# A change to a kernel

A Trainium2 kernel in raw Bass. Each change is traced through the code before it is run; then its result is given, and at the end why.

## The inputs

From the reference program:

~~~python
D_MODEL = 1024
BATCH = 1
SEQ = 512
DEPTH = 2
D_MIX = D_MODEL
HG_HEADS = 4
HG_DK = 128
HG_DV = 128
HG_W = HG_HEADS * HG_DV
HG_CHUNK = 64
NSA_HEADS = 8
NSA_KV_HEADS = 2
NSA_DH = 64
NSA_G = NSA_HEADS // NSA_KV_HEADS
NSA_W = NSA_HEADS * NSA_DH
KV_W = NSA_KV_HEADS * NSA_DH
CMP_BLOCK = 32
CMP_STRIDE = 16
CMP_HIDDEN = 128
SLC_BLOCK = 64
SLC_TOPK = 16
SLC_Q_BLOCK = 64
WINDOW = 512
Q_BLOCK = 128
FORCE_SCORE = 1e4
ROPE_THETA = 500000.0
ROPE_DIM = NSA_DH // 4
PLE_DIM = 256
RMS_EPS = 1e-6
IN_SPLITS = (HG_W,) * 5 + (NSA_W,) + (KV_W,) * 6 + (3 * NSA_HEADS, NSA_W)
IN_COLS = 5 * HG_W + NSA_W + 6 * KV_W + 3 * NSA_HEADS + NSA_W
N_MIXERS = 3
MEM_LEN = 256
DA_HEADS = 8
DA_HEAD_DIM = 64
DA_QBLOCK = 128
ROPE_THETA_2 = 10000.0
POOL_WINDOWS = (2, 4, 8, 16)
POOL_GROUPS = len(POOL_WINDOWS)
POOL_GROUP_DIM = D_MODEL // POOL_GROUPS
RET_HEADS = 4
RET_QK_DIM = D_MODEL // RET_HEADS
RET_V_DIM = 2 * RET_QK_DIM
RET_CHUNK = 128
XA_HEADS = 4
D_FF = 2816
LN_EPS = 1e-5
def setup_inputs(seed=0):
    out = dict(first_inputs(seed))
    for name, value in second_inputs(seed + 1).items():
        if name != "x":
            out[name + "_2"] = value
    return out
def setup_inputs(seed=0):
    import zlib
    import numpy as np
    out = dict(_drawn_inputs(seed))
    spreads = {}
    factors = {'norm_g': 2.875,
     'hgrn_onorm_g': 6.525,
     'nsa_qnorm_g': 8.0,
     'nsa_knorm_g': 8.0,
     'cmp_pe': 6.379,
     'ple_norm_g': 7.566,
     'da_lam_k_2': 2.735,
     'da_subln_g_2': 23.909,
     'pool_b_2': 4.067,
     'pool_scale_2': 25.389}
    for name, (base, spread) in spreads.items():
        noise = np.random.default_rng([zlib.crc32(name.encode()), seed]).standard_normal(out[name].shape)
        drawn = base * np.exp(spread * noise) if base else spread * noise
        out[name] = __import__('jax').numpy.asarray(drawn.astype(out[name].dtype))
    for name, factor in factors.items():
        out[name] = (out[name] * factor).astype(out[name].dtype)
    return out
~~~

## The kernel

This version passes the check below. Parts that the changes do not touch are left out, as marked.

~~~python
from contextlib import ExitStack
import numpy as np
import concourse.bass as bass
from concourse import mybir
P = 128
T = 512
TT = T // P
D = 1024
KC = D // P
DEPTH = 2
NF = 22
MEM = 256
# ... lines 13 to 28 left out
RING = 4
TAIL = 3
RMS_EPS = 1e-6
LN_EPS = 1e-5
ALPHA = (2 * DEPTH) ** 0.25
# ... lines 34 to 50 left out
CC, NCONST = columns([("mean", P), ("ident", P), ("block", P), ("e64", 32), ("e128", 32), ("rot", P)])
COUNTS = {
    "sumsq": dict(sq=KC, s2=KC - 2),
    "rms": dict(stat=1, act_stat=1, var=1, v=KC, xh=KC, xl=KC),
    "ln": dict(stat=2, act_stat=2, var=1, v=KC, xh=KC, xl=KC, hn=KC),
    "split": dict(xh=KC, xl=KC),
    "front": dict(slab=36, prod=36, took=2, ev_a=ACT_TOOK[-1], ev_v=DVE_TOOK[-1], kk=8, blocks=32, cmp_p=5, cmp_a=5,
                  cmp_v=3, lvl_k=4 * (LEVELS - 2), lvl_v=4 * LEVELS, lvl_p=4 * LEVELS, lbs=2, ax=12, hpv=4, ob=4,
# ... lines 59 to 68 stand in the diff
    "da_norm": dict(gst=8, gsq=8, gvar=1, gact=1, grs=1, gbc=8, gused=8),
    "xa_project": dict(slab=24, prod=16, took=10),
    "xa": dict(qk=16, ex=16, mx=16, pn=16, tr=16, pt=16, pv=4, oe=8),
    "xa_rest": dict(slab=8, prod=4, took=4),
    "pool": dict(slab=16, prod=12, took=6, pl=KC, plp=4, plz=KC, ple=KC, r=KC, sq=KC, s2=KC - 2),
    "split_memory": dict(msplit=2),
}
def plan():
    order = [("sumsq", 0, 0)]
    for l in range(DEPTH):
        order += [("rms", l, 0), ("front", l, 0), ("nsa", l, 0), ("split", l, 0), ("w_out", l, 0),
# ... lines 80 to 92 left out
    for kind, layer, which in order:
        add = dict(COUNTS[kind])
# ... lines 95 to 104 left out
        before = stages[-1]["kind"] if stages else None
        stages.append(dict(kind=kind, layer=layer, which=which, before=before, pooled=before == "pool",
                           own_sq=before in ("sumsq", "pg", "pool"), **now))
# ... lines 108 to 110 left out
class Steps:
    def __init__(self, eng, sem):
        self.eng, self.sem, self.n, self.reg = eng, sem, 0, None
    def __call__(self, ins):
        ins.then_inc(self.sem, 1)
# ... lines 116 to 128 left out
def program(nc, x_t, slabs, prm1, prm2, consts, rope, masks, cmp_tab, spread, causal, w1, pp_w, p_t,
            pool_w, mem_t, positions, out):
    f32, f32r, bf16, i32 = mybir.dt.float32, mybir.dt.float32r, mybir.dt.bfloat16, mybir.dt.int32
    A, F, AX = mybir.AluOpType, mybir.ActivationFunctionType, mybir.AxisListType.X
    stages, total = plan()
    n_slabs = total["slab"]
    assert n_slabs == slabs.shape[0] and n_slabs % 4 == 0, (n_slabs, slabs.shape)
    ctx = ExitStack()
    with ctx:
# ... lines 138 to 156 left out
        sq = keep("sq", [P, 2, T])
        s12 = keep("s12", [P, 2, T])
        s1, s2 = s12[:, 0, :], s12[:, 1, :]
# ... lines 160 to 174 left out
        xh, xl = keep("xh", [P, KC, T], f32r), keep("xl", [P, KC, T], f32r)
# ... lines 176 to 225 left out
        bank = [ctx.enter_context(nc.psum_tensor(f"bank{i}", [P, T], f32)) for i in range(8)]
        mean_m = cst[:, CC["mean"]:CC["mean"] + P]
# ... lines 228 to 240 left out
            return 0 if j % 2 == 0 else 6
        def stat_banks(st):
            if st["pooled"]:
                return bank[2][:], bank[3][:], bank[6][:]
            if st["kind"] == "ln":
# ... lines 246 to 253 stand in the diff
            m = 2 ** (lv - 2)
            nb = T // (2 * m)
            tot = proj[:, HF + hd, :] if m == 1 else (tot_a if lv % 2 else tot_b)[:, hd, 0:2 * nb]
            q = proj[:, HQ + hd, :].rearrange("p (b two m) -> p b two m", two=2, m=m)[:, :, 1, :]
            k = hk[:, hd, :].rearrange("p (b two m) -> p b two m", two=2, m=m)[:, :, 0, :]
# ... lines 259 to 264 left out
        w_high, w_low = sem("w_high"), sem("w_low")
        prod = sem("prod")
        took_a, took_v = sem("took_a"), sem("took_v")
# ... lines 268 to 272 left out
        S = {k: sem("s_" + k) for k in total if k not in ("slab", "prod", "took")}
# ... lines 274 to 276 left out
        def _(sp):
# ... lines 278 to 284 left out
            with sp.Fori(1, n_slabs // RING) as i:
                for n in range(RING):
                    sp.wait_ge(w_low, i * RING + (n - RING + 1))
# ... lines 288 to 295 left out
        def _(pool):
            def low(n, i=None):
                pool.wait_ge(w_high, n + 1 if i is None else i * RING + (n + 1))
                nc.gpsimd.tensor_tensor(wl[:, n % RING, :], raw[:, n % RING, :], wh[:, n % RING, :], A.subtract
                                        ).then_inc(w_low, 1)
            def lows(first, count):
                with pool.Fori(0, count // RING) as i:
                    for n in range(RING):
                        low(first + n, i)
                for n in range(count // RING * RING, count):
                    low(first + n)
            def norm(st):
                for c in range(KC):
                    pool.wait_ge(S["xh"], st["xh"] + c + 1)
                    if st["kind"] == "ln":
# ... lines 311 to 316 stand in the diff
                for c in range(1, KC):
                    nc.gpsimd.tensor_tensor(h[:, c, :], h[:, c, :], s1, A.subtract).then_inc(centred, 1)
            def cosines(st, n, ready, x, table):
                for j in range(n):
# ... lines 321 to 324 left out
                    nc.gpsimd.tensor_tensor(sq[:, j % 2, :], x(j), table[:, 0, :], A.mult).then_inc(S["xcos"], 1)
# ... lines 326 to 372 left out
            lows(0, RING)
            for st, after in zip(stages, stages[1:] + [total]):
                if st["kind"] in ("rms", "ln") and after["xh"] > st["xh"]:
                    norm(st)
                elif st is stages[-1]:
                    centre_last(st)
                elif st["kind"] == "front":
                    front(st)
                elif st["kind"] == "nsa":
                    nsa(st)
# ... lines 383 to 388 stand in the diff
        def _(pe):
            def passes(dst, high_l, low_l, high_r, low_r, first, last):
                w = dst.shape[1]
                cut = w // 2 if w == T else w
                parts = [slice(a, a + cut) for a in range(0, w, cut)]
                for n, c in enumerate(parts):
                    nc.tensor.matmul(dst[:, c], high_l, high_r[:, c], start=first and n == 0, stop=False)
                for c in parts:
                    nc.tensor.matmul(dst[:, c], high_l, low_r[:, c], start=False, stop=False)
                for n, c in enumerate(parts):
                    out = nc.tensor.matmul(dst[:, c], low_l, high_r[:, c], start=False,
                                           stop=last and n == len(parts) - 1)
                return out
            def tile_of(n, j):
                return wh[:, n % RING, j * P:(j + 1) * P], wl[:, n % RING, j * P:(j + 1) * P]
# ... lines 404 to 412 left out
            def pair(slab, kind, act_h, act_l, w, high_in=None, low_in=None):
                banks = [bank[2 * kind + o][:, 0:w] for o in range(2)]
                for k in range(KC if low_in is None else KC + 1):
                    if low_in is None:
                        if high_in is not None:
                            high_in(k)
                        for o in range(2):
                            a, b = tile_of(slab + o, k)
                            last = passes(banks[o], a, b, act_h[:, k, :], act_l[:, k, :], k == 0, k == KC - 1)
                        continue
                    if k < KC:
                        high_in(k)
                        for o in range(2):
                            a, b = tile_of(slab + o, k)
                            part(banks[o], ((a, act_h[:, k, :]), (b, act_h[:, k, :])), k == 0, False)
                    if k:
                        low_in(k - 1)
                        for o in range(2):
                            a, _ = tile_of(slab + o, k - 1)
                            last = part(banks[o], ((a, act_l[:, k - 1, :]),), False, k == KC)
                return last
            def products(st, slab, ticket, step, pairs, split_base, act_h=xh, act_l=xl, w=T, resumed=False):
                if not resumed:
                    pe.wait_ge(took_a, ticket)
                    pe.wait_ge(took_v, ticket)
                def high_in(k):
                    pe.wait_ge(S["xh"], split_base + k + 1)
                def low_in(k):
                    pe.wait_ge(S["xl"], split_base + k + 1)
                def two(i):
                    for j in range(2):
                        pe.wait_ge(w_low, i * 4 + (slab + 2 * j + 2))
                        if ticket + j > 0:
                            pe.wait_ge(took_a, i * 2 + (ticket + j - 1))
                            pe.wait_ge(took_v, i * 2 + (ticket + j - 1))
                        two_steps = (high_in, low_in) if split_base is not None and j == 0 else ()
                        pair(slab + 2 * j, j, act_h, act_l, w, *two_steps).then_inc(prod, 1)
                if pairs == 2:
                    two(0)
                else:
                    with pe.Fori(0, pairs // 2) as i:
                        two(i)
            def token_major(slab, ticket, banks, act_h, act_l, tiles, w, split_base):
                pe.wait_ge(took_a, ticket)
                pe.wait_ge(took_v, ticket)
                for s in range(4):
                    pe.wait_ge(w_low, slab + s + 1)
# ... lines 460 to 463 left out
                    for c, low in steps:
                        if split_base is not None:
                            pe.wait_ge(S["xl" if low else "xh"], split_base + c + 1)
                        k = c % 2
                        b_h, b_l = wh[:, n, k * 512:k * 512 + w], wl[:, n, k * 512:k * 512 + w]
                        for t in range(tiles):
                            ts = slice(t * P, (t + 1) * P)
                            terms = ((act_l[:, c, ts], b_h),) if low else ((act_h[:, c, ts], b_h), (act_h[:, c, ts], b_l))
                            last = part(bank[banks + t][:, 0:w], terms, c == 0 and not low, c == KC - 1 and low)
                    last.then_inc(prod, 1)
            def rms(st):
                if st["pooled"]:
                    return
                b_mean, b_sq, _ = stat_banks(st)
                if st["kind"] == "ln":
                    pe.wait_ge(S["s1"], st["s1"])
                    nc.tensor.matmul(b_mean, mean_m, s1, start=True, stop=False)
# ... lines 481 to 492 stand in the diff
                    pe.wait_ge(side_in, 16 * (3 + 3 * st["layer"]))
# ... lines 494 to 500 stand in the diff
                    pe.wait_ge(S["sq"], st["sq"] - (1 if st["own_sq"] and o == 0 else 0))
                    if o and st["took"]:
                        pe.wait_ge(took_a, st["took"])
                    last = nc.tensor.matmul(b_sq, mean_m, sq[:, o, :], start=False, stop=(o == 1))
                last.then_inc(S["stat"], 1)
            def front(st):
                token_major(st["slab"], st["took"], 4, xh, xl, TT, T, st["xl"] - KC)
                token_major(st["slab"] + 4, st["took"], 0, xh, xl, TT, VG, None)
                chunk0 = st["slab"] + 8
                def chunk(j, ks):
                    if ks[0] == 0:
                        pe.wait_ge(w_low, chunk0 + j + 1)
                        if j == 0:
                            pe.wait_ge(took_a, st["took"] + 1)
                            pe.wait_ge(took_v, st["took"] + 1)
# ... lines 516 to 588 left out
                pe.wait_ge(took_a, st["took"] + 2)
                pe.wait_ge(took_v, st["took"] + 2)
# ... lines 591 to 677 left out
            def nsa(st):
# ... lines 679 to 722 left out
                for u in range(UNITS):
# ... lines 724 to 735 left out
                        turn(u, i)
                    if u:
                        values_unit(u - 1)
                    if more:
                        score_step(u + 1, 2)
# ... lines 741 to 747 stand in the diff
                                            pin[:, k, :], start=(k == 0), stop=(k == 1))
                return last
            def pg(st):
                pe.wait_ge(took_a, st["took"])
                pe.wait_ge(took_v, st["took"])
                for o in range(2):
                    embed(1, o)
                for j in range(4):
                    pe.wait_ge(w_low, st["slab"] + 2 * j + 2)
                    if j >= 2:
                        pe.wait_ge(took_v, st["took"] + j - 1)
                        pe.wait_ge(took_a, st["took"] + j - 1)
                    two_steps = (lambda k: pe.wait_ge(S["xh"], st["xh"] - KC + k + 1),
                                 lambda k: pe.wait_ge(S["xl"], st["xl"] - KC + k + 1)) if j == 0 else ()
# ... lines 762 to 771 left out
            def ffn_out(st):
                def one(slab, k_h, k_l, first):
                    for o in (4, 5, 6, 7, 0, 1, 2, 3):
                        if first and o < 4 and o % 2 == 0:
                            pe.wait_ge(took_a, st["took"] - 1 + o // 2)
                            pe.wait_ge(took_v, st["took"] - 1 + o // 2)
                        a, b = tile_of(slab, o)
                        last = passes(bank[o][:], a, b, k_h, k_l, first, False)
                    last.then_inc(prod, 1)
                for k in range(TAIL):
                    pe.wait_ge(w_low, st["slab"] + k + 1)
                    pe.wait_ge(S["hl"], st["hl"] - NF + k + 1)
                    one(st["slab"] + k, hh[:, k, :], hl[:, k, :], k == 0)
                with pe.Fori(0, (NF - 2 * TAIL) // 4) as i:
                    for n in range(TAIL, TAIL + 4):
                        pe.wait_ge(w_low, i * 4 + (st["slab"] + n + 1))
                        pe.wait_ge(S["hl"], i * 4 + (st["hl"] - NF + n + 1))
                        one(st["slab"] + n, flat(hh[:, bass.ds(i * 4 + n, 1), :]), flat(hl[:, bass.ds(i * 4 + n, 1), :]),
                            False)
                pe.wait_ge(w_low, st["slab"] + NF)
                pe.wait_ge(S["hl"], st["hl"])
                for o in range(KC):
# ... lines 794 to 800 stand in the diff
                pe.wait_ge(took_v, st["took"])
                for j in range(KC):
                    pe.wait_ge(w_low, st["slab"] + 2 * j + 2)
                    if j >= 2:
                        pe.wait_ge(S["rin"], st["rin"] + 2 * (j - 2) + 2)
                        pe.wait_ge(S["rcp"], st["rcp"] + 2 * (j - 2) + 2)
                    steps = (lambda k: pe.wait_ge(S["xh"], st["xh"] - KC + k + 1),
                             lambda k: pe.wait_ge(S["xl"], st["xl"] - KC + k + 1)) if j == 0 else ()
                    pair(st["slab"] + 2 * j, j % 2, xh, xl, T, *steps).then_inc(prod, 1)
                token_major(st["slab"] + 16, st["took"], 4, xh, xl, TT, T, None)
                pe.wait_ge(S["rin"], st["rin"] + 16)
                pe.wait_ge(S["rcp"], st["rcp"] + 16)
                token_major(st["slab"] + 20, st["took"], 0, xh, xl, TT, T, None)
            def da(st):
                pe.wait_ge(took_a, st["took"])
                pe.wait_ge(took_v, st["took"])
                pe.wait_ge(S["dp_v"], st["dp_v"])
                nc.tensor.matmul(bank[6][:, 0:2], mean_m, lam[:, 0:2], start=True, stop=True).then_inc(S["dp_p"], 1)
# ... lines 819 to 873 left out
            def xa(st):
                tiles_left = 0 if st["layer"] else 2
                pe.wait_ge(took_a, st["took"] - tiles_left)
                pe.wait_ge(took_v, st["took"] - tiles_left)
# ... lines 878 to 906 left out
            def pool_mix(st):
                pe.wait_ge(S["msplit"], st["msplit"])
                pe.wait_ge(took_a, st["took"])
                pe.wait_ge(took_v, st["took"])
                def keys_pair(j):
                    pe.wait_ge(w_low, st["slab"] + 2 * j + 2)
                    if j >= 2:
                        pe.wait_ge(took_a, st["took"] + j - 1)
                        pe.wait_ge(took_v, st["took"] + j - 1)
                    pair(st["slab"] + 2 * j, j % 2, mh, ml, MEM).then_inc(prod, 1)
# ... lines 917 to 930 left out
                pe.wait_ge(took_a, st["took"] + 3)
                pe.wait_ge(took_v, st["took"] + 3)
# ... lines 933 to 935 left out
                pe.wait_ge(took_a, st["took"] + 4)
                pe.wait_ge(took_v, st["took"] + 4)
                def statistics(c):
                    pe.wait_ge(S["r"], st["r"] + c + 1)
                    first = nc.tensor.matmul(bank[2][:], mean_m, h[:, c, :], start=(c == 0), stop=(c == KC - 1))
                    pe.wait_ge(S["sq"], st["sq"] + c + 1)
                    second = nc.tensor.matmul(bank[3][:], mean_m, sq[:, c % 2, :], start=(c == 0), stop=(c == KC - 1))
                    if c == KC - 1:
                        first.then_inc(S["stat"], 1)
                        second.then_inc(S["stat"], 1)
                    elif c < KC - 2:
                        second.then_inc(S["s2"], 1)
# ... lines 948 to 968 left out
        def _(act):
            step = Steps(act, act_steps)
            table = nc.scalar.preload_act_table
            def high(n, slab=None):
                if isinstance(n, int):
                    if n >= n_slabs:
                        return
                    act.wait_ge(raw_in[n % RING], 16 * (n // RING + 1))
                    slot = n % RING
                else:
                    i, at = n
                    act.wait_ge(raw_in[at % RING], i * 16 + 16 * (at // RING + 1))
                    slot = at % RING
                nc.scalar.copy(wh[:, slot, :], raw[:, slot, :]).then_inc(w_high, 1)
            def squares(st, c):
                act.wait_ge(S["r"], st["r"] + c + 1)
                if c >= 2:
                    act.wait_ge(S["s2"], st["s2"] + c - 1)
                nc.scalar.activation(sq[:, c % 2, :], h[:, c, :], F.Square).then_inc(S["sq"], 1)
            def sumsq(st):
                for c in range(KC):
                    act.wait_ge(x_in[c], 16)
                    if c >= 2:
                        act.wait_ge(S["s2"], st["s2"] + c - 1)
                    nc.scalar.activation(sq[:, c % 2, :], h[:, c, :], F.Square).then_inc(S["sq"], 1)
            def pair_squares(st, j):
                for c in (2 * j, 2 * j + 1):
                    if c % 2:
# ... lines 997 to 1006 stand in the diff
                high(st["slab"] + 2 * j + RING + 1)
                for o in range(2):
                    nc.scalar.copy(xk[:, 2 * j + o, :], bank[2 * (j % 2) + o][:, 0:MEM]).then_inc(took_v if o else took_a, 1)
            def norm(st):
                last_one = st["kind"] == "ln" and (st["layer"], st["which"]) == (1, 3)
                b_mean, b_var, b_y = stat_banks(st)
                act.wait_ge(S["stat"], st["stat"] + 1)
                if (st["kind"], st["layer"], st["which"]) == ("ln", 0, 0):
                    act.dma_start(dpos[:], positions.broadcast_to([P, T])).then_inc(block2_in, 16)
                    act.dma_start(dspr[:], spread).then_inc(block2_in, 16)
# ... lines 1017 to 1025 stand in the diff
                    act.wait_ge(S["v"], st["v"] + c + 1)
                    v = tb[:, c % 2, :]
                    if st["kind"] == "rms":
                        nc.scalar.copy(xh[:, c, :], v).then_inc(S["xh"], 1)
                    else:
                        b = par(COL2, "ln_b", (st["layer"] * 4 + st["which"]) * KC + c)
                        if last_one:
                            nc.scalar.activation(h[:, c, :], v, F.Identity, bias=b).then_inc(final, 1)
                        elif (st["layer"], st["which"]) == (1, 0):
                            nc.scalar.activation(h[:, c, :], v, F.Identity, bias=b).then_inc(S["hn"], 1)
                        else:
                            nc.scalar.activation(xh[:, c, :], v, F.Identity, bias=b).then_inc(S["xh"], 1)
                            nc.scalar.activation(h[:, c, :], v, F.Identity, bias=b).then_inc(S["hn"], 1)
            def split(st):
                if st["which"] == 0:
                    act.wait_ge(S["pv"], st["pv"] - 1)
                    for c in range(KC):
# ... lines 1043 to 1046 left out
                        nc.scalar.copy(xh[:, c, :], proj[:, (HGO if c < 4 else NZ - 4) + c, :]).then_inc(S["xh"], 1)
                elif st["which"] == 1:
                    for c in range(KC):
                        act.wait_ge(S["r"], st["r"] - KC + c + 1)
                        nc.scalar.copy(xh[:, c, :], h[:, c, :]).then_inc(S["xh"], 1)
# ... lines 1052 to 1054 left out
                else:
                    for c in range(KC):
                        act.wait_ge(S["oe"], st["oe"] - KC + c + 1)
                        nc.scalar.copy(xh[:, c, :], xq[:, c, :]).then_inc(S["xh"], 1)
            def copy_pairs(st, slab, ticket, step0, pairs, dst, w=T):
                def two(i):
                    for j in range(2):
                        act.wait_ge(prod, i * 2 + (step0 + j + 1))
                        high((i, slab + 2 * j + RING))
                        high((i, slab + 2 * j + RING + 1))
                        nc.scalar.copy(flat(dst[:, bass.ds(i * 4 + 2 * j, 1), :]), bank[2 * j][:, 0:w]
                                       ).then_inc(took_a, 1)
                with act.Fori(0, pairs // 2) as i:
                    two(i)
            def copy_tiles(slab, step0, banks, tiles, dst, w):
                for s in range(4):
                    act.wait_ge(prod, step0 + s + 1)
# ... lines 1072 to 1076 left out
                last.then_inc(took_a, 1)
            def front(st):
                act.wait_ge(S["xl"], st["xl"])
                act.wait_ge(S["v"], st["v"])
                act.dma_start(w1v[:], w1[st["layer"], 1]).then_inc(side_in, 16)
                copy_tiles(st["slab"], st["prod"], 4, TT, vt[:], T)
                copy_tiles(st["slab"] + 4, st["prod"] + 4, 0, TT, vgt[:], VG)
# ... lines 1084 to 1110 left out
                def square(at, j, ap):
                    if j >= 2:
                        act.wait_ge(S["gst"], st["gst"] + at + j - 1)
                    nc.scalar.activation(sq[:, j % 2, :], ap, F.Square).then_inc(S["gsq"], 1)
# ... lines 1115 to 1204 left out
                nc.scalar.activation(tb[0:16, 0, :], s2[0:16, :], F.Abs_reciprocal_sqrt).then_inc(S["gact"], 1)
# ... lines 1206 to 1212 left out
            def group_rstd(st):
                table(F.Abs_reciprocal_sqrt)
                act.wait_ge(S["gvar"], st["gvar"] + 1)
                nc.scalar.activation(sg[0:16, 0, :], s2[0:16, :], F.Abs_reciprocal_sqrt).then_inc(S["gact"], 1)
            def group_squares(st, chunks):
                for j, ap in enumerate(chunks):
                    if j >= 2:
                        act.wait_ge(S["gst"], st["gst"] + j - 1)
                    nc.scalar.activation(sq[:, j % 2, :], ap, F.Square).then_inc(S["gsq"], 1)
# ... lines 1222 to 1268 left out
            def w_out(st):
                table(F.Abs_reciprocal_sqrt)
                for j in range(4):
                    act.wait_ge(prod, st["prod"] + j + 1)
                    high(st["slab"] + 2 * j + RING)
# ... lines 1274 to 1280 stand in the diff
                    if j < 3:
                        act.wait_ge(prod, st["prod"] + j + 1)
                        high(st["slab"] + 2 * j + RING)
                        high(st["slab"] + 2 * j + RING + 1)
                    else:
                        act.wait_ge(S["gates"], st["gates"] + 1)
                    if j:
                        act.wait_ge(took_v, st["took"] + j)
                    step(nc.scalar.activation(sg[:, 0, :], bank[gates_home(j)][:], F.Sigmoid))
                    nc.scalar.activation(sg[:, 1, :], bank[gates_home(j) + 1][:], F.Sigmoid).then_inc(took_a, 1)
                    if st["layer"] == 0:
                        if j == 3:
                            table(F.Abs_reciprocal_sqrt)
                            high(st["slab"] + 2 * j + RING)
# ... lines 1295 to 1301 left out
            def ffn_in(st):
                table(F.Silu)
                def two(i):
                    for j in range(2):
                        act.wait_ge(prod, i * 2 + (st["prod"] + j + 1))
                        nc.scalar.activation(sg[:, j, :], bank[2 * j][:], F.Silu).then_inc(took_a, 1)
                        high((i, st["slab"] + 2 * j + RING))
                        high((i, st["slab"] + 2 * j + RING + 1))
                        act.wait_ge(took_v, i * 2 + (st["took"] + j + 1))
                        nc.scalar.copy(flat(hh[:, bass.ds(i * 2 + j, 1), :]), tb[:, j, :]).then_inc(S["hh"], 1)
                with act.Fori(0, NF // 2) as i:
                    two(i)
            def ffn_out(st):
                table(F.Abs_reciprocal_sqrt)
                with act.Fori(0, (NF - 2 * TAIL) // 4) as i:
                    for n in range(4):
                        act.wait_ge(prod, i * 4 + (st["prod"] + n + 1))
                        high((i, st["slab"] + n + RING))
                for k in range(NF - 2 * TAIL, NF - TAIL):
                    act.wait_ge(prod, st["prod"] + k + 1)
# ... lines 1322 to 1331 stand in the diff
                nc.scalar.activation(drop[:, 1, :], tb[:, 0, :], F.Sin).then_inc(S["dp_a"], 1)
                act.wait_ge(S["dp_v"], st["dp_v"] + 3)
                nc.scalar.activation(drop[:, 0, :], tb[:, 1, :], F.Sin).then_inc(S["dp_a"], 1)
            def da_project(st):
# ... lines 1336 to 1352 left out
                    copy_tiles(st["slab"] + 16 + 4 * half, st["prod"] + 8 + 4 * half, 4 - 4 * half, TT,
                               dv[:, :, 512 * half:512 * half + 512], T)
# ... lines 1355 to 1394 left out
            def da_norm(st):
# ... lines 1396 to 1398 left out
                for c in range(KC):
                    act.wait_ge(S["gused"], st["gused"] + c + 1)
                    nc.scalar.copy(xh[:, c, :], dq[:, c, :]).then_inc(S["xh"], 1)
# ... lines 1402 to 1405 left out
                    copy_tiles(st["slab"] + 16 + 4 * half, st["prod"] + 8 + 4 * half, 4 + 2 * half, MT,
                               xv[:, :, 512 * half:512 * half + 512], T)
            def xa(st):
                table(F.Exp)
                def one(u, t):
                    exp(st, u, t, 1.0 / 16, xpa[:, u % 2, t, :], MEM)
# ... lines 1412 to 1422 left out
            def pool_mix(st):
# ... lines 1424 to 1454 left out
                def values_half(half):
                    for t in range(MT):
                        nc.scalar.copy(xv[:, t, half * T:half * T + T], bank[4 + t][:]).then_inc(took_v if t else took_a, 1)
# ... lines 1458 to 1483 left out
            does = dict(rms=norm, ln=norm, split=split, front=front, nsa=nsa, w_out=w_out, pg=pg, ffn_in=ffn_in,
                        ffn_out=ffn_out, da_prep=da_prep, da_project=da_project, da=da, da_norm=da_norm,
                        xa_project=xa_project, xa=xa, pool=pool_mix, xa_rest=xa_rest, split_memory=split_memory)
            for st in stages[1:]:
                if st["kind"] in does:
                    if st["kind"] == "ln" and (st["layer"], st["which"]) == (1, 0):
                        act.dma_start(pside[:], pool_w).then_inc(side_in, 16)
                    does[st["kind"]](st)
        @blk.vector
        def _(dve):
            step = Steps(dve, dve_steps)
            V = nc.vector
            def newton(y, var, tmp, dst):
# ... lines 1497 to 1513 stand in the diff
                dve.wait_ge(S["xh"], st["xh"] + c + 1)
                V.tensor_tensor(xl[:, c, :], src, xh[:, c, :], A.subtract).then_inc(S["xl"], 1)
                dve.wait_ge(S["xl"], st["xl"] + c + 1)
            def norm(st):
                ln = st["kind"] == "ln"
                last_one = ln and (st["layer"], st["which"]) == (1, 3)
                unsplit = ln and (st["layer"], st["which"]) == (1, 0)
                var, (b_mean, b_var, b_y) = sq[:, 0, :], stat_banks(st)
                if ln:
                    if (st["layer"], st["which"]) == (0, 0):
                        dve.wait_ge(side_in, 16 * 7)
                    eps = LN_EPS * (4 if st["which"] in (0, 3) else 1)
                    dve.wait_ge(S["act_stat"], st["act_stat"] + 1)
                    if last_one:
                        V.tensor_copy(s1, b_mean).then_inc(mean_kept, 1)
                    dve.wait_ge(S["stat"], st["stat"] + 2)
                    step(V.tensor_tensor(b_var, b_var, sg[:, 0, :], A.subtract))
                    V.tensor_scalar(var, b_var, 0.0, eps, A.max, A.add).then_inc(S["var"], 1)
                    step(V.tensor_tensor(sg[:, 0, :], h[:, 0, :], b_mean, A.subtract))
                    dve.wait_ge(S["act_stat"], st["act_stat"] + 2)
                else:
                    dve.wait_ge(S["stat"], st["stat"] + 1)
                    V.tensor_scalar(var, b_var, RMS_EPS, None, A.add).then_inc(S["var"], 1)
# ... lines 1537 to 1541 left out
                for c in range(KC):
# ... lines 1543 to 1551 left out
                    else:
                        g = par(COL1, "norm_g" if st["which"] == 0 else "ple_g", st["layer"] * KC + c)
                        src = h[:, c, :]
                        if c >= 2:
                            dve.wait_ge(S["xl"], st["xl"] + c - 1)
# ... lines 1557 to 1561 left out
                elif not last_one:
                    dve.wait_ge(S["xl"], st["xl"] + KC)
# ... lines 1564 to 1566 left out
            def copy_pairs(step0, pairs, dst, w=T):
                with dve.Fori(0, pairs // 2) as i:
                    for j in range(2):
                        dve.wait_ge(prod, i * 2 + (step0 + j + 1))
                        V.tensor_copy(flat(dst[:, bass.ds(i * 4 + 2 * j + 1, 1), :]), bank[2 * j + 1][:, 0:w]
                                      ).then_inc(took_v, 1)
            def copy_tiles(step0, banks, tiles, dst, w):
                dve.wait_ge(prod, step0 + 4)
# ... lines 1575 to 1578 left out
                last.then_inc(took_v, 1)
            def group_rstd(st, n, eps):
                dve.wait_ge(S["gst"], st["gst"] + n)
                V.tensor_scalar(s2[0:16, :], bank[0][0:16, :], eps, None, A.add).then_inc(S["gvar"], 1)
                dve.wait_ge(S["gvar"], st["gvar"] + 1)
                dve.wait_ge(S["gact"], st["gact"] + 1)
                newton(sg[0:16, 0, :], s2[0:16, :], sg[0:16, 1, :], s1[0:16, :]).then_inc(S["grs"], 1)
            def front(st):
                copy_tiles(st["prod"], 4, TT, vt[:], T)
                copy_tiles(st["prod"] + 4, 0, TT, vgt[:], VG)
# ... lines 1589 to 1591 left out
                def rows_var(nth, n):
                    dve.wait_ge(S["gst"], st["gst"] + n)
                    V.tensor_scalar(s2[0:16, :], bank[6][0:16, :], RMS_EPS, None, A.add).then_inc(S["gvar"], 1)
                def rows_rstd(nth, w):
                    dve.wait_ge(S["gvar"], st["gvar"] + nth + 1)
                    dve.wait_ge(S["gact"], st["gact"] + nth + 1)
                    newton(w[0:16, 0, :], s2[0:16, :], w[0:16, 1, :], s1[0:16, :]).then_inc(S["grs"], 1)
# ... lines 1599 to 1664 left out
                def turn(j):
# ... lines 1666 to 1669 left out
                    if j < 4:
                        V.tensor_tensor(proj[:, HQ + j, :], x, m, A.add).then_inc(S["roped"], 1)
# ... lines 1672 to 1719 left out
            def nsa(st):
# ... lines 1721 to 1757 left out
                for u in range(UNITS):
                    peaks(u + 1, 0)
                    weigh(u, 2)
                    peaks(u + 1, 1)
                    weigh(u + 1, 0)
                    peaks(u + 1, 2)
                    weigh(u + 1, 1)
# ... lines 1765 to 1810 stand in the diff
                        if st["layer"]:
                            for c in range(KC - 2):
                                lower(st, c, h[:, c, :])
                        dve.wait_ge(prod, st["prod"] + 4)
                    step(V.tensor_tensor(tb[:, 0, :], sg[:, 0, :], bank[embed_home(j)][:], A.mult))
                    V.tensor_tensor(tb[:, 1, :], sg[:, 1, :], bank[embed_home(j) + 1][:], A.mult).then_inc(took_v, 1)
                    dve.wait_ge(took_v, st["took"] + j + 1)
                    for o in range(2):
                        c = 2 * j + o
                        V.tensor_tensor(h[:, c, :], h[:, c, :], tb[:, o, :], A.add).then_inc(S["r"], 1)
                    if st["layer"]:
                        dve.wait_ge(S["r"], st["r"] + 2 * j + 2)
                        continue
                    for o in range(2):
                        add_squares(st, 2 * j + o, S["sq"], st["sq"] + 2 * j + o + 1)
            def ffn_in(st):
                with dve.Fori(0, NF // 2) as i:
                    for j in range(2):
                        dve.wait_ge(took_a, i * 2 + (st["took"] + j + 1))
                        V.tensor_tensor(tb[:, j, :], sg[:, j, :], bank[2 * j + 1][:], A.mult).then_inc(took_v, 1)
# ... lines 1831 to 1856 left out
            def da_project(st):
# ... lines 1858 to 1863 left out
                def roped(j, o):
# ... lines 1865 to 1867 left out
                    V.tensor_tensor(home(c), home(c), turning(j, o), A.add).then_inc(S["roped"], 1)
# ... lines 1869 to 1877 left out
                    copy_tiles(st["prod"] + 8 + 4 * half, 4 - 4 * half, TT, dv[:, :, 512 * half:512 * half + 512], T)
            def da(st):
# ... lines 1880 to 1889 left out
                def mix(u, i):
# ... lines 1891 to 1901 left out
                    for t in STEPS[i]:
                        e, p0, p1 = entry(t, 1), da_cols(u, 0, t), da_cols(u, 1, t)
                        V.scalar_tensor_tensor(out=p1, in0=p1, scalar=small[:, 3, u % 2, e:e + 1], in1=p0, op0=A.mult,
                                               op1=A.add).then_inc(S["pn"], 1)
# ... lines 1906 to 1934 left out
                    copy_tiles(st["prod"] + 8 + 4 * half, 4 + 2 * half, MT, xv[:, :, 512 * half:512 * half + 512], T)
# ... lines 1936 to 1994 left out
            does = dict(sumsq=sumsq, rms=norm, ln=norm, split=split, front=front, nsa=nsa, w_out=w_out, pg=pg, ffn_in=ffn_in,
                        ffn_out=ffn_out, da_prep=da_prep, da_project=da_project, da=da,
# ... lines 1997 to 2038 left out
    return dict(consts=consts, rope=rope, masks=masks, cmp_tab=cmp_tab, spread=spread.reshape(16, 8 * P),
                causal=causal, inv=inv2[np.arange(P) % 32][:, None],
                cnt=np.tile(cnt.reshape(1, 64), (P, 1)))
# ... lines 2042 to 2145 left out
~~~

## The check

Each version is built for the chip and then run in the instruction-level simulator with its race detector on. The run must end, and the outputs must be finite and agree with the reference within bounds. A version can fail by a data race, a semaphore race, a deadlock, NaN or inf, wrong values, a read of memory that it has not written, or a refusal by the build. The simulator fills memory that was never written with NaN and refuses most reads of bytes that still belong to an earlier tile.

## Change 1, to the kernel above

~~~diff
--- before.py
+++ after.py
@@ -59,10 +59,10 @@
                   gst=10, gsq=10, gvar=2, gact=2, grs=2, gbc=10, gused=10, rot=6, roped=6, xcos=6,
                   sil=1, ca_p=1, ca_v=2, ca_a=4, ca_t=1),
     "nsa": dict(qk=24, ex=64, mx=24, pn=24, tr=48, pt=48, pv=8, oe=4, yg=4, yh=4),
-    "w_out": dict(slab=8, prod=4, took=4, r=KC // 2, sq=KC // 2, s2=KC - 2, s1=1, e2=1),
+    "w_out": dict(slab=8, prod=5, took=4, r=KC // 2, sq=KC // 2, s2=KC - 1, s1=KC - 2),
     "pg": dict(slab=8, prod=4, took=4, gates=1, r=KC, sq=KC, s2=KC - 2),
     "ffn_in": dict(slab=2 * NF, prod=NF, took=NF, hh=NF, hv=NF, hl=NF),
-    "ffn_out": dict(slab=NF, prod=NF - TAIL + 4, took=4, r=KC // 2, sq=KC // 2, s2=KC - 2, s1=1, e2=1),
+    "ffn_out": dict(slab=NF, prod=NF - TAIL + 5, took=4, r=KC // 2, sq=KC // 2, s2=KC - 1, s1=KC - 2),
     "da_project": dict(slab=24, prod=16, took=2, rin=16, rcp=16, roped=16),
     "da_prep": dict(dp_v=3, dp_a=3, dp_p=1),
     "da": dict(qk=24, ex=64, mx=24, pn=32, tr=32, pt=32, pv=8, oe=8),
@@ -246,8 +246,8 @@
                 return bank[4][:], bank[5][:], bank[6][:]
             v = 0 if st["which"] == 0 else 4
             return None, bank[v][:], bank[v + 1][:]
-        def last_even_square(kind):
-            return bank[0 if kind == "ffn_out" else 7][:]
+        def square_home(kind, c):
+            return sq[:, 1, :] if c == KC - 1 else bank[(0 if kind == "ffn_out" else 6) + c % 2][:]
         def cat(ap, n):
             return ap.rearrange("p (m o) -> p m o", o=1).broadcast_to([P, ap.shape[1], n])
         def level(lv, hd):
@@ -311,6 +311,35 @@
                         pool.wait_ge(S["hn"], st["hn"] + c + 1)
                     nc.gpsimd.tensor_tensor(xl[:, c, :], h[:, c, :] if st["kind"] == "ln" else tb[:, c % 2, :],
                                             xh[:, c, :], A.subtract).then_inc(S["xl"], 1)
+            def sums(st, j):
+                for c in (2 * j, 2 * j + 1):
+                    if c == KC - 1:
+                        return
+                    if c % 2:
+                        pool.wait_ge(took_v, st["took"] + j + 1)
+                    else:
+                        pool.wait_ge(S["r"], st["r"] + j + 1)
+                    if c == 0:
+                        continue
+                    if c > 1:
+                        pool.wait_ge(S["s1"], st["s1"] + c - 1)
+                    nc.gpsimd.tensor_tensor(s1, h[:, 0, :] if c == 1 else s1, h[:, c, :], A.add).then_inc(S["s1"], 1)
+            def w_out(st):
+                for j in range(4):
+                    if j < 3:
+                        low(st["slab"] + 2 * j + RING)
+                        low(st["slab"] + 2 * j + RING + 1)
+                    else:
+                        low(st["slab"] + 2 * j + RING)
+                    if st["which"]:
+                        sums(st, j)
+                low(st["slab"] + 7 + RING)
+            def ffn_out(st, n):
+                lows(st["slab"] + RING, NF - TAIL)
+                for j in range(4):
+                    sums(st, j)
+                for k in range(NF - TAIL, n):
+                    low(st["slab"] + k + RING)
             def centre_last(st):
                 pool.wait_ge(mean_kept, 1)
                 pool.wait_ge(S["stat"], st["stat"] + 2)
@@ -383,6 +412,10 @@
                 elif st["kind"] == "split_memory":
                     pool.wait_ge(S["msplit"], st["msplit"] + 1)
                     nc.gpsimd.tensor_tensor(ml[:], xm[:], mh[:], A.subtract).then_inc(S["msplit"], 1)
+                elif st["kind"] == "w_out":
+                    w_out(st)
+                elif st["kind"] == "ffn_out":
+                    ffn_out(st, min(NF, n_slabs - st["slab"] - RING))
                 elif after["slab"] > st["slab"]:
                     lows(st["slab"] + RING, min(after["slab"] + RING, n_slabs) - st["slab"] - RING)
         @blk.tensor
@@ -481,12 +514,8 @@
                 pe.wait_ge(S["s2"], st["s2"])
                 nc.tensor.matmul(b_sq, mean_m, s2, start=True, stop=False)
                 if st["kind"] == "ln":
-                    for c in (KC - 2, KC - 1):
-                        pe.wait_ge(S["r"], st["r"])
-                        if c == KC - 1:
-                            pe.wait_ge(took_v, st["took"])
-                        last = nc.tensor.matmul(b_mean, mean_m, h[:, c, :], start=False, stop=(c == KC - 1))
-                    last.then_inc(S["stat"], 1)
+                    pe.wait_ge(took_v, st["took"])
+                    nc.tensor.matmul(b_mean, mean_m, h[:, KC - 1, :], start=False, stop=True).then_inc(S["stat"], 1)
                 if st["kind"] == "rms" and st["which"] == 1:
                     pe.wait_ge(took_a, st["took"] - 1)
                     pe.wait_ge(took_v, st["took"] - 1)
@@ -494,7 +523,7 @@
                     embed(0, 0)
                     embed(0, 1)
                 if not st["own_sq"]:
-                    pe.wait_ge(S["e2"], st["e2"])
+                    pe.wait_ge(took_a, st["took"])
                     nc.tensor.matmul(b_sq, mean_m, sq[:, 1, :], start=False, stop=True).then_inc(S["stat"], 1)
                     return
                 for o in range(2):
@@ -741,7 +770,19 @@
                     turn(u, 5)
                 values_unit(UNITS - 1)
             def w_out(st):
-                products(st, st["slab"], st["took"], st["prod"], 4, st["xl"] - KC)
+                products(st, st["slab"], st["took"], st["prod"], 2, st["xl"] - KC)
+                for j in (2, 3):
+                    pe.wait_ge(w_low, st["slab"] + 2 * j + 2)
+                    pe.wait_ge(took_a, st["took"] + j - 1)
+                    pe.wait_ge(took_v, st["took"] + j - 1)
+                    if j == 2:
+                        pair(st["slab"] + 4, 0, xh, xl, T).then_inc(prod, 1)
+                        continue
+                    for o in range(2):
+                        for k in range(KC):
+                            a, b = tile_of(st["slab"] + 6 + o, k)
+                            last = passes(bank[2 + o][:], a, b, xh[:, k, :], xl[:, k, :], k == 0, k == KC - 1)
+                        last.then_inc(prod, 1)
             def embed(j, o):
                 for k in range(2):
                     last = nc.tensor.matmul(bank[embed_home(j) + o][:], side[:, 2 * (2 * j + o) + k, :],
@@ -794,7 +835,7 @@
                     for k in range(NF - TAIL, NF):
                         a, b = tile_of(st["slab"] + k, o)
                         last = passes(bank[o][:], a, b, hh[:, k, :], hl[:, k, :], False, k == NF - 1)
-                    if o % 2:
+                    if o % 2 or o == KC - 2:
                         last.then_inc(prod, 1)
             def da_project(st):
                 pe.wait_ge(took_a, st["took"])
@@ -997,10 +1038,13 @@
                         act.wait_ge(took_v, st["took"] + j + 1)
                     else:
                         act.wait_ge(S["r"], st["r"] + j + 1)
-                    if c >= 2:
+                    if 2 <= c < KC - 1:
                         act.wait_ge(S["s2"], st["s2"] + c - 1)
-                    nc.scalar.activation(last_even_square(st["kind"]) if c == KC - 2 else sq[:, c % 2, :], h[:, c, :],
+                    nc.scalar.activation(square_home(st["kind"], c), h[:, c, :],
                                          F.Square).then_inc(took_a if c % 2 else S["sq"], 1)
+                    if c == KC - 2 and st["kind"] == "ffn_out":
+                        act.wait_ge(prod, st["prod"] + NF - TAIL + 5)
+                        high(st["slab"] + NF - TAIL + RING)
             def memory_pair(st, j):
                 act.wait_ge(prod, st["prod"] + j + 1)
                 high(st["slab"] + 2 * j + RING)
@@ -1017,9 +1061,14 @@
                 if st["kind"] == "ln":
                     nc.scalar.activation(sg[:, 0, :], b_mean, F.Square).then_inc(S["act_stat"], 1)
                 if st["before"] == "ffn_out":
+                    high(st["slab"] - 2 + RING)
+                elif st["before"] == "w_out" and st["kind"] == "ln":
+                    act.wait_ge(prod, st["prod"])
                     high(st["slab"] - 1 + RING)
                 act.wait_ge(S["var"], st["var"] + 1)
                 nc.scalar.activation(b_y, sq[:, 0, :], F.Abs_reciprocal_sqrt).then_inc(S["act_stat"], 1)
+                if st["before"] == "ffn_out":
+                    high(st["slab"] - 1 + RING)
                 for c in range(KC):
                     if (st["kind"], st["layer"], st["which"]) == ("ln", 1, 0) and c in (2, 6):
                         memory_pair(st, 0 if c == 2 else 1)
@@ -1274,7 +1323,9 @@
                     if j < 3:
                         high(st["slab"] + 2 * j + RING + 1)
                     pair_squares(st, j)
-                high(st["slab"] + 7 + RING)
+                if st["which"] == 0:
+                    act.wait_ge(prod, st["prod"] + 5)
+                    high(st["slab"] + 7 + RING)
             def pg(st):
                 table(F.Sigmoid)
                 for j in range(4):
@@ -1322,10 +1373,7 @@
                     high(st["slab"] + k + RING)
                 for j in range(4):
                     act.wait_ge(prod, st["prod"] + NF - TAIL + j + 1)
-                    if j == 3:
-                        high(st["slab"] + NF - TAIL + RING)
                     pair_squares(st, j)
-                high(st["slab"] + NF - TAIL + RING + 1)
             def da_prep(st):
                 table(F.Sin)
                 act.wait_ge(S["dp_v"], st["dp_v"] + 2)
@@ -1497,17 +1545,13 @@
                 step(V.scalar_tensor_tensor(out=tmp, in0=y, scalar=-0.5, in1=y, op0=A.mult, op1=A.mult))
                 step(V.tensor_tensor(tmp, tmp, var, A.mult))
                 return V.scalar_tensor_tensor(out=dst, in0=tmp, scalar=1.5, in1=y, op0=A.add, op1=A.mult)
-            def clear_sums(ln):
-                step(V.memset(s2, 0.0))
-                if ln:
-                    step(V.memset(s1, 0.0))
             def add_squares(st, c, sem_, value):
                 dve.wait_ge(sem_, value)
                 if c < KC - 2:
                     V.tensor_tensor(s2, s2, sq[:, c % 2, :], A.add).then_inc(S["s2"], 1)
                     dve.wait_ge(S["s2"], st["s2"] + c + 1)
             def sumsq(st):
-                clear_sums(False)
+                step(V.memset(s2, 0.0))
                 for c in range(KC):
                     add_squares(st, c, S["sq"], st["sq"] + c + 1)
             def lower(st, c, src):
@@ -1765,46 +1809,38 @@
                     if u >= 2 and u % 2 == 0:
                         out_pair(u // 2 - 1)
                 out_pair(3)
-            def residual(st, j, a, banks, ln):
-                for o in range(2):
-                    c = 2 * j + o
-                    ins = V.scalar_tensor_tensor(out=h[:, c, :], in0=h[:, c, :], scalar=a, in1=bank[banks + o][:],
-                                                 op0=A.mult, op1=A.add)
-                    if o:
-                        ins.then_inc(took_v, 1)
-                        dve.wait_ge(took_v, st["took"] + j + 1)
+            def residual(st, j, a, banks, step0):
+                def one(c, b):
+                    return V.scalar_tensor_tensor(out=h[:, c, :], in0=h[:, c, :], scalar=a, in1=b, op0=A.mult, op1=A.add)
+                def squares(c):
+                    if c % 2:
+                        dve.wait_ge(took_a, st["took"] + j + 1)
                     else:
-                        ins.then_inc(S["r"], 1)
-                        dve.wait_ge(S["r"], st["r"] + j + 1)
+                        dve.wait_ge(S["sq"], st["sq"] + j + 1)
+                    V.tensor_tensor(s2, s2, square_home(st["kind"], c), A.add).then_inc(S["s2"], 1)
+                    dve.wait_ge(S["s2"], st["s2"] + c + 1)
+                dve.wait_ge(prod, step0 + j + 1)
+                one(2 * j, bank[banks][:]).then_inc(S["r"], 1)
+                dve.wait_ge(S["r"], st["r"] + j + 1)
                 if j == 3:
-                    dve.wait_ge(S["sq"], st["sq"] + 4)
-                    dve.wait_ge(took_a, st["took"] + 4)
-                    V.tensor_tensor(sq[:, 1, :], last_even_square(st["kind"]), sq[:, 1, :], A.add).then_inc(S["e2"], 1)
-                    return
-                if ln:
-                    for o in range(2):
-                        ins = V.tensor_tensor(s1, s1, h[:, 2 * j + o, :], A.add)
-                        if j == 2 and o:
-                            ins.then_inc(S["s1"], 1)
-                            dve.wait_ge(S["s1"], st["s1"] + 1)
-                        else:
-                            step(ins)
-                add_squares(st, 2 * j, S["sq"], st["sq"] + j + 1)
-                add_squares(st, 2 * j + 1, took_a, st["took"] + j + 1)
+                    squares(KC - 2)
+                    dve.wait_ge(prod, step0 + 5)
+                one(2 * j + 1, bank[banks + 1][:]).then_inc(took_v, 1)
+                dve.wait_ge(took_v, st["took"] + j + 1)
+                if j < 3:
+                    squares(2 * j)
+                    squares(2 * j + 1)
             def w_out(st):
-                ln = st["which"] > 0
-                clear_sums(ln)
+                step(V.memset(s2, 0.0))
                 for j in range(4):
-                    dve.wait_ge(prod, st["prod"] + j + 1)
-                    residual(st, j, ALPHA if ln else 1.0, 2 * (j % 2), ln)
+                    residual(st, j, ALPHA if st["which"] else 1.0, 2 * (j % 2), st["prod"])
             def ffn_out(st):
-                clear_sums(True)
+                step(V.memset(s2, 0.0))
                 for j in range(4):
-                    dve.wait_ge(prod, st["prod"] + NF - TAIL + j + 1)
-                    residual(st, j, 2 * ALPHA, 2 * j, True)
+                    residual(st, j, 2 * ALPHA, 2 * j, st["prod"] + NF - TAIL)
             def pg(st):
                 if st["layer"] == 0:
-                    clear_sums(False)
+                    step(V.memset(s2, 0.0))
                 for j in range(4):
                     dve.wait_ge(took_a, st["took"] + j + 1)
                     if j == 3:
~~~

### Trace

1. Hunks in order.
- COUNTS: `w_out` prod 5, s2 7, s1 6; `ffn_out` prod NF-TAIL+5; e2 gone.
- `square_home` replaces `last_even_square`: banks 6/7 (`w_out`), banks 0/1 (`ffn_out`), `sq[:, 1, :]` for c=7.
- Pool gains `sums`, `w_out`, `ffn_out`, writing `s1`, incrementing `s1` and w_low; its dispatch gains two branches.
- PE `rms`: one h matmul for the mean, a wait on took_a in place of e2. PE `w_out`: two pairs, one pair, then two single outputs. PE `ffn_out`: an extra increment at o=6.
- ACT `pair_squares`, `norm`, `w_out`, `ffn_out`: moved `high` calls, new waits on prod.
- DVE: `clear_sums` removed, `residual` rewritten, s2 taking c=0..6.

2. Do the prod counts match? PE `w_out`: `products(..., 2, ...)` runs `two(0)` for 2 increments, j=2 adds one, j=3 adds one per o, giving 5. PE `ffn_out`: 3 in the first TAIL loop, 16 in the Fori, then `if o % 2 or o == KC - 2` at o=1,3,5,6,7, giving 19+5. Both match COUNTS.

3. Do the s2 counts match? DVE `squares(c)` increments for c=0..5 in j<3 and for c=6 in j=3, so 7. PE waits `S["s2"], st["s2"]`, multiplies s2, then `sq[:, 1, :]` after `took_a, st["took"]`, which is the c=7 square. Every chunk enters once.

4. Do ACT and DVE wait on each other in j=3? DVE writes h6, increments r, then waits sq+4. ACT at c=6 waits r+4 and s2+5; the fifth s2 increment comes from c=4, already done. ACT writes the square and increments sq; DVE adds it, waits prod+5 and writes h7. ACT's c=7 waits took_v+4. The chain advances.

5. Square banks. In `ffn_out`, c=0 writes bank 0 after `S["r"]`+1, which follows DVE's read of bank 0; c=1 writes bank 1 after took_v+1. c=2 reuses bank 0 after s2+1, when DVE's read of c=0 has completed. c=6 needs s2+5, so c=4 is consumed. In `w_out`, products use banks 0 to 3 and the squares banks 6 and 7. Readers of banks 6/7 in the preceding attention stages are partly left out; the first square follows a product that needed all eight xh chunks. Next, `ln` writes banks 4 and 5 after s1 and s2; in `ffn_out` the c=4 and c=5 residuals precede those counts. ACT's b_y in bank 6 comes after var. No PSUM clash shows in printed lines. VectorE takes one PSUM input per instruction here, as the Trainium skill's page "PSUM — Partial Sum Buffer" requires, and Pool's operands in `sums` are h and s1, both SBUF.

6. `sums` on Pool: j=0 gives c=1 with `h[:, 0, :]` + `h[:, 1, :]`, after r+1 and took_v+1; s1 becomes 1. c=2 waits s1+1, and so on to c=6, which waits s1+5 and brings it to 6. c=7 returns, and PE adds `h[:, KC - 1, :]` after `took_v, st["took"]`. The mean is complete. For `w_out` with which 0, no sums run though COUNTS lists s1=6. The earlier code likewise listed 1 and incremented nothing there, so an adjustment must stand in left-out lines 95 to 104; its form is unseen.

7. Weight slots in `w_out`. At j=3 ACT calls `high(slab + 6 + RING)` after prod+4, when PE has finished slab 6. `slab + 7 + RING` follows prod+5, here or in `norm` under `before == "w_out"`. Pool calls low for +4..+9 in j=0..2, +10 in j=3, then +11: eight in all. Its `sums(st, 3)` before the last low needs r+4, which needs prod+4, from slabs already lowered. This advances.

8. Weight slots in a middle `ffn_out`. ACT highs: 16 in the Fori, k=16,17,18, then +19 after prod+24, and +20 and +21 in `norm` as `high(st["slab"] - 2 + RING)` and `- 1`. That makes 22. Pool: `lows(st["slab"] + RING, NF - TAIL)` does 19, then sums, then k=19..21 with n=22. Pool's nineteenth low waits for ACT's k=18 high, which precedes the squares. Matched.

9. What of the last `ffn_out`? `last_one` is ln (1, 3), whose eps factor 4 pairs with the 2*ALPHA residual of `ffn_out`; ln has no slab count, and `stages[-1]` is the stage given to `centre_last`. So this `ffn_out` consumes the final 22 slabs, and slab = n_slabs - 22. The dispatch passes `min(NF, n_slabs - st["slab"] - RING)` = min(22, 18) = 18. Inside, is the first call bounded by n?

10. It is not: `lows(st["slab"] + RING, NF - TAIL)` uses 19. In `lows`, `Fori(0, 19 // 4)` does 16 lows, indices slab+4 to slab+19; then n=16,17,18 give slab+20, slab+21, slab+22. The last index is n_slabs, and `low` issues `pool.wait_ge(w_high, n_slabs + 1)`. The removed route computed `min(after["slab"] + RING, n_slabs) - st["slab"] - RING` = 18. `range(NF - TAIL, n)` = range(19, 18) is empty, so only the trailing loop is clamped.

11. Can w_high reach n_slabs + 1? ACT's k loop: k=16 is slab+20, k=17 is slab+21 = n_slabs-1, k=18 is slab+22 = n_slabs, where `high` meets `if n >= n_slabs: return`. The calls in `pair_squares` and `norm` return as well. One increment per slab makes n_slabs the maximum. Pool never leaves the wait.

12. What hangs from it? Pool's `sums` for this stage stands behind the stuck low, so `s1` is never incremented. PE in ln (1, 3) stops at `pe.wait_ge(S["s1"], st["s1"])`; stat never rises, ACT and DVE `norm` stop, and no final output is written.

13. Weighing. The unreachable wait on w_high is certain on every schedule, late in the program. Earlier stages show no race in the printed lines; the s1 adjustment and older readers of banks 6/7 stay unseen, as smaller risks. The forecast is a hang at Pool's nineteenth low of the last `ffn_out`.

Verdict before the run: it deadlocks (chance of passing: 3 in 100).

### Result

The version deadlocked.

~~~text
DeadlockException: Deadlock detected!
simulate(): machine quiescent with 36 timeline(s) still parked — deadlock:
  core 0 I-115: parked on SemWait { wait: SyncWait { sync_type: semaphore, id: 115, ant_name: Some("final"), wait_mode: sem_ge_imm, wait_value: Some(1), wait_reg: None }, receive_overhead_ns: 0 }
  core 0 I-1335: parked on SemWait { wait: SyncWait { sync_type: semaphore, id: 104, ant_name: Some("w_high"), wait_mode: sem_ge_imm, wait_value: Some(465), wait_reg: None }, receive_overhead_ns: 35 }
  core 0 I-15990: parked on SemWait { wait: SyncWait { sync_type: semaphore, id: 179, ant_name: Some("s_s1"), wait_mode: sem_ge_imm, wait_value: Some(42), wait_reg: None }, receive_overhead_ns: 29 }
  core 0 I-18930: parked on SemWait { wait: SyncWait { sync_type: semaphore, id: 183, ant_name: Some("s_stat"), wait_mode: sem_ge_imm, wait_value: Some(19), wait_reg: None }, receive_overhead_ns: 8 }
[cut]
~~~

## Trying a fix

Steps 9 to 12 found this fault. The `w_high` line's 465 is `n_slabs + 1`, with 464 slabs: Pool's nineteenth low of the last `ffn_out`. The `s_s1` line's 42 and the `s_stat` and `final` waits are the consequences; the first `lows` call needs the bound n.

~~~diff
--- before.py
+++ after.py
@@ -336,5 +336,5 @@
                 low(st["slab"] + 7 + RING)
             def ffn_out(st, n):
-                lows(st["slab"] + RING, NF - TAIL)
+                lows(st["slab"] + RING, min(n, NF - TAIL))
                 for j in range(4):
                     sums(st, j)
~~~

With n = 18 the last stage lowers 16 slabs in the Fori and two after it, ending at `w_high` 464, and then runs `sums`; the later range is empty. With n = 22 the count stays 19 plus 3. The wait for 42 on `s1` fits seven stages of six sums. What remains is a race that the hang hid, in the last stage's `sums` or in the last norm, which looks unlikely. Chance of passing: 88 in 100.

The patched version passed the check.

The pass confirms that bounding the first group of lows ends the hang, with no second fault behind it in the check; the patched version was not run on a chip. It cures the fault and gives up nothing: no wait is added, and where `n` is 22 the count stays 19. The dispatch's `n` already carries the right limit, so no other place needs mending. The forecast's seven stages of six sums rest on left-out lines of `plan`.

## Why change 1 failed

A wait for at least a count needs a producer that can reach that count. The rule comes from the code: `high` returns at `n >= n_slabs`, so no low may ask for more. Before the change, the `min(after["slab"] + RING, n_slabs)` of the shared branch kept the last stage within it. A chip would hang too (not run): the Trainium skill's page "Debugging Trainium Hangs" names unsatisfiable semaphore waits as a cause.

The trace in hindsight. Steps 9 to 12 decided it and hold: the clamp that covers only the trailing loop, the last index, the `high` that returns there, and the chain through `s1` and stat.

Step 6 left the unused s1 count for `w_out` with which 0 to unseen lines. The pass fits an adjustment there, since PE's waits on `s1` are all met, but its form stays unseen. Step 5 left earlier readers of banks 6 and 7 open; the patched version keeps those bank choices, and its pass closes that doubt for the check only, not for a chip.

To carry over. When a shared loop is replaced by a stage's own code with a fixed count, run the last stage, and clamp every part of the count to what remains, comparing each wait with the producer's early return.
